# A change to a kernel

A Trainium2 kernel in Tile for eight cores. Each change is traced through the code before it is run; then its result is given, and at the end why.

## The inputs

From the reference program:

~~~python
D_MODEL = 1024
BATCH = 1
SEQ = 512
DEPTH = 2
A_HEADS = 4
A_NOPE = 64
A_ROPE = 32
A_V = 64
Q_LORA = 192
KV_LORA = 128
ROPE_THETA = 10000.0
B_HEADS = 4
B_DIM = 64
DILATED_PATTERNS = ((128, 1), (512, 4), (2048, 16))
DIL_BLOCK = 128
C_HEADS = 4
C_DIM = 64
IDX_HEADS = 8
IDX_DIM = 32
IDX_TOPK_MAX = 256
D_HEADS = 4
D_QK = 32
D_V = 64
BRANCH_WIDTH = 256
MIX_WIDTH = 4 * BRANCH_WIDTH
NUM_BUCKETS = 32
MAX_DISTANCE = 2048
BIAS_HEADS = B_HEADS + C_HEADS + D_HEADS
Q_BLOCK = 128
NEG_INF = -1e30
EPS = 1e-6
SPLIT_SIZES = (
    Q_LORA, KV_LORA, A_ROPE, BRANCH_WIDTH,
    BRANCH_WIDTH, BRANCH_WIDTH, BRANCH_WIDTH, BRANCH_WIDTH,
    BRANCH_WIDTH, BRANCH_WIDTH, BRANCH_WIDTH, IDX_HEADS * IDX_DIM, IDX_DIM, IDX_HEADS, BRANCH_WIDTH,
    2 * D_HEADS * D_QK, 2 * D_HEADS * D_QK, D_HEADS * D_V, BRANCH_WIDTH,
)
IN_COLS = sum(SPLIT_SIZES)
kernel_name = "hybrid_mla_dilated_dsa_diff_parallel_heads"
_drawn_inputs = setup_float32
def setup_float32(seed: int = 0) -> dict:
    key = jax.random.key(0)
    ks = jax.random.split(key, 12)
    nrm = jax.random.normal
    return {
        "x": nrm(ks[0], (BATCH, SEQ, D_MODEL), jnp.float32),
        "w_in": nrm(ks[1], (DEPTH, D_MODEL, IN_COLS), jnp.float32) * D_MODEL ** -0.5,
        "w_out": nrm(ks[2], (DEPTH, MIX_WIDTH, D_MODEL), jnp.float32) * MIX_WIDTH ** -0.5,
        "norm_pre": 1.0 + 0.05 * nrm(ks[3], (DEPTH, D_MODEL), jnp.float32),
        "norm_post": 1.0 + 0.05 * nrm(ks[4], (DEPTH, D_MODEL), jnp.float32),
        "mla_q_norm": 1.0 + 0.05 * nrm(ks[5], (DEPTH, Q_LORA), jnp.float32),
        "mla_kv_norm": 1.0 + 0.05 * nrm(ks[6], (DEPTH, KV_LORA), jnp.float32),
        "mla_w_uq": nrm(ks[7], (DEPTH, Q_LORA, A_HEADS * (A_NOPE + A_ROPE)), jnp.float32) * Q_LORA ** -0.5,
        "mla_w_ukv": nrm(ks[8], (DEPTH, KV_LORA, A_HEADS * (A_NOPE + A_V)), jnp.float32) * KV_LORA ** -0.5,
        "diff_lambda": 0.1 * nrm(ks[9], (DEPTH, 4, D_QK), jnp.float32),
        "diff_subln": 1.0 + 0.05 * nrm(ks[10], (DEPTH, D_V), jnp.float32),
        "rel_bias": 0.5 * nrm(ks[11], (NUM_BUCKETS, BIAS_HEADS), jnp.float32),
    }
def setup_float32(seed=0):
    import zlib
    import numpy as np
    out = dict(_drawn_inputs(seed))
    spreads = {}
    factors = {'mla_q_norm': 3.823}
    for name, (base, spread) in spreads.items():
        noise = np.random.default_rng([zlib.crc32(name.encode()), seed]).standard_normal(out[name].shape)
        drawn = base * np.exp(spread * noise) if base else spread * noise
        out[name] = jnp.asarray(drawn.astype(out[name].dtype))
    for name, factor in factors.items():
        out[name] = (out[name] * factor).astype(out[name].dtype)
    return out
def setup_inputs():
    return {k: jnp.asarray(v).astype(jnp.bfloat16) for k, v in setup_float32(0).items()}
~~~

## The kernel

This version passes the check below. Parts that the changes do not touch are left out, as marked.

~~~python
import math
import numpy as np
import ml_dtypes
from concourse import mybir
import concourse.bass as bass
ALU = mybir.AluOpType
ACT = mybir.ActivationFunctionType
AX = mybir.AxisListType.X
F32 = mybir.dt.float32
BF16 = mybir.dt.bfloat16
NEG = -1e30
EPS = 1e-6
BUCKET_START = [0, 1, 2, 3, 4, 5, 6, 7, 8, 9, 10, 11, 12, 13, 14, 15, 16, 22, 30, 40, 54, 73, 99, 134, 182, 246, 332, 450]
FL = 1024
FC = 640
NR = 4
def input_shard_spec():
    return {
        "x": (None, ("core_b", "hbm", "core_a"), None),
        "mla_w_uq": (None, None, ("core_b", "hbm")),
        "mla_w_ukv": (None, None, ("core_b", "hbm")),
    }
def _bf(a):
    return np.ascontiguousarray(a).astype(ml_dtypes.bfloat16)
def _consts():
# ... lines 26 to 31 left out
    mult = (d <= 128).astype(np.int64) + (d % 4 == 0) + (d % 16 == 0)
# ... lines 33 to 42 left out
    eye = np.eye(128, dtype=np.float32)
# ... lines 44 to 46 left out
    dup = np.tile(np.eye(64, dtype=np.float32), (2, 2))
# ... lines 48 to 77 left out
    return _bf(np.tile(cmask.reshape(8, 1, 64, 512), (1, 2, 1, 1)).reshape(1024, 512)), _bf(e), _bf(sel), _bf(np.concatenate([eye, flip, dup], 1)), rk.reshape(512, 128), rq.reshape(128, 256), small
def kernel(tc, ins, outs):
# ... lines 80 to 82 left out
    RG = [list(range(8))]
    ccm, ce, csel, ceye, crk, crq, csm = _consts()
    ccm = nc.inline_tensor(ccm, "c_cm")
    ce, csel, ceye = nc.inline_tensor(ce, "c_e"), nc.inline_tensor(csel, "c_sel"), nc.inline_tensor(ceye, "c_eye")
# ... lines 87 to 89 left out
    with (
# ... lines 91 to 99 left out
        tc.tile_pool(name="dr", bufs=1, space=bass.MemoryType.DRAM) as dr,
        tc.manual_schedule(),
    ):
        def mm_ps():
            return pmm.tile([128, 512], F32, name="mm")
        def tp_ps():
            return ptp.tile([128, 4, 128], F32, name="tp")
        def sm_ps():
            return po.tile([128, 512], F32, name="o")
        dma = nc.sync.dma_start
        adma = nc.scalar.dma_start
        def halves(t, src):
            for c in range(2):
                dma(out=t[64 * c:64 * c + 64, :], in_=src[c])
        h_sb = cst.tile([128, 512], F32, name="h_sb")
        xb = cst.tile([128, 512], BF16, name="xb")
        small = cst.tile([128, 228], F32, name="small")
        pairf = small[:, 64:192]
        epsb = small[:, 29:30]
        eye = cst.tile([128, 384], BF16, name="eye")
        ident, flip, dup = eye[:, 0:128], eye[:, 128:256], eye[:, 256:384]
        gpre, gpost = [None, None], [None, None]
        def gain(dst, src, L, nm, q):
            a = cst.tile([128, 512], BF16, name=f"{nm}{L}")
            for c in range(2):
                q(out=a[64 * c:64 * c + 64, :], in_=src[L, 512 * c:512 * c + 512].partition_broadcast(64))
            dst[L] = a
        W1, WK4, W2, WKR, WT, WUQ, WUKV, GB, GQ, WO, WC = ([None, None] for _ in range(11))
        wv = [w_in[L, :, :].rearrange("(k p) n -> p k n", p=128) for L in range(2)]
        def load_w1(L):
            w1 = wp.tile([128, 8, 296], BF16, name="w1")
            dma(out=w1[:, :, 256:296], in_=wv[L][:, :, 2656:2696])
            for i in range(2):
                dma(out=w1[:, 4 * i:4 * i + 4, 0:256], in_=wv[L][:, 4 * i:4 * i + 4, 2400:2656])
            W1[L] = w1
        def prep_w1(L):
            wk4 = wp.tile([128, 8, 4, 32], BF16, name="wk4")
            for i in range(4):
                (nc.vector if L == 0 and i % 2 else nc.gpsimd).tensor_copy(wk4[:, :, i, :], W1[L][:, :, 256:288])
            WK4[L] = wk4
        def load_w2(L):
            w2 = wp.tile([128, 8, 352], BF16, name="w2")
            for i in range(2):
                dma(out=w2[:, 4 * i:4 * i + 4, :], in_=wv[L][:, 4 * i:4 * i + 4, 0:352])
            W2[L] = w2
        def load_gq(L, q):
            gqb = wp.tile([128, 4], BF16, name="gqb")
            for i, n in ((0, 128), (1, 64)):
                q(out=gqb[0:n, i:i + 1], in_=ins["mla_q_norm"][L, 128 * i:128 * i + n].unsqueeze(1))
            q(out=gqb[:, 2:3], in_=ins["mla_kv_norm"][L, :].unsqueeze(1))
            GB[L] = gqb
        def load_sub(L):
            for c in range(2):
                dma(out=GB[L][64 * c:64 * c + 64, 3:4], in_=ins["diff_subln"][L, :].unsqueeze(1))
        def prep_w2(L):
            w2, gqb = W2[L], GB[L]
            wkr = wp.tile([128, 8, 2, 64], BF16, name="wkr")
            gp = nc.gpsimd.tensor_copy
            for c in range(2):
                gp(wkr[:, :, 0, 32 * c:32 * c + 32], w2[:, :, 320:352])
                gp(wkr[:, :, 1, 32 * c:32 * c + 16], w2[:, :, 336:352])
                gp(wkr[:, :, 1, 32 * c + 16:32 * c + 32], w2[:, :, 320:336])
            gq = wp.tile([128, 4], F32, name="gq")
            gp(gq[:, 0:1], gqb[:, 0:1])
            gp(gq[0:64, 1:2], gqb[0:64, 1:2])
            gp(gq[:, 2:3], gqb[:, 2:3])
            GQ[L], WKR[L] = gq, wkr
        def load_wt(L, blocks):
            if WT[L] is None:
                WT[L] = wp.tile([128, 8, 640], BF16, name="wt")
            for c0, blk in blocks:
                dma(out=WT[L][:, :, blk * 64:blk * 64 + 64], in_=wv[L][:, :, bass.ds(c0 + 64 * hd, 64)])
        WT_QK = ((864, 0), (3208, 1), (608, 4), (2952, 5))
        WT_VG = ((1120, 2), (3464, 3), (352, 6), (1376, 7), (3720, 8), (3720, 9))
        def load_wu(L):
            wukv = wp.tile([128, 128], BF16, name="wukv")
            dma(out=wukv[:], in_=ins["mla_w_ukv"][L, :, :])
            wuq = wp.tile([128, 2, 128], BF16, name="wuq")
            for i, n in ((0, 128), (1, 64)):
                dma(out=wuq[0:n, i, 0:96], in_=ins["mla_w_uq"][L, 128 * i:128 * i + n, :])
            WUQ[L], WUKV[L] = wuq, wukv
        def prep_wu(L):
            wuq = WUQ[L]
            for i, n in ((0, 128), (1, 64)):
                nc.gpsimd.tensor_copy(wuq[0:n, i, 96:112], wuq[0:n, i, 80:96])
                nc.gpsimd.tensor_copy(wuq[0:n, i, 112:128], wuq[0:n, i, 64:80])
            nc.gpsimd.tensor_scalar(out=GQ[L][:, 3:4], in0=GB[L][:, 3:4], scalar1=0.2 + 0.6 * math.exp(-0.3 * L), scalar2=None, op0=ALU.mult)
        def load_wc(L, kv):
            if WC[L] is None:
                WC[L] = wq.tile([128, 8, 1024], BF16, name="wc")
            wc = WC[L]
            if kv:
                for i in range(4):
                    dma(out=wc[:, 2 * i:2 * i + 2, 256:768], in_=wv[L][:, 2 * i:2 * i + 2, 1888:2400])
            else:
                for i in range(2):
                    dma(out=wc[:, 4 * i:4 * i + 4, 0:256], in_=wv[L][:, 4 * i:4 * i + 4, 1632:1888])
                    dma(out=wc[:, 4 * i:4 * i + 4, 768:1024], in_=wv[L][:, 4 * i:4 * i + 4, 2696:2952])
        def load_wo(L):
            wo = wq.tile([128, 8, 1024], BF16, name="wo")
            hdn = lambda a: w_out[L, a:a + 256, :].rearrange("(h d) n -> d h n", d=64)
            for i in range(4):
                dma(out=wo[0:64, i:i + 1, :], in_=hdn(0)[:, i:i + 1, :])
                dma(out=wo[64:128, i:i + 1, :], in_=hdn(256)[:, i:i + 1, :])
            for i in range(2):
                dma(out=wo[:, 4 + i, :], in_=w_out[L, 768 + 128 * i:896 + 128 * i, :])
                dma(out=wo[:, 6 + i, :], in_=w_out[L, 512 + 128 * i:640 + 128 * i, :])
            WO[L] = wo
        for c in range(2):
            dma(out=xb[64 * c:64 * c + 64, :], in_=x[0, :, 512 * c:512 * c + 512])
        adma(out=small[:], in_=csm[:, :])
        adma(out=eye[:], in_=ceye[:, :])
        gain(gpre, ins["norm_pre"], 0, "gpre", adma)
        load_w1(0)
        pid = nc.partition_id()
        par = pid // 4
        hd = pid % 4
        e_sb = cst.tile([35, FL + FC], BF16, name="e_sb")
        dma(out=e_sb[:, 0:FL], in_=ce[:, bass.ds(64 - 64 * par, FL)])
        dma(out=e_sb[:, FL:FL + FC], in_=ce[:, bass.ds(512 - 128 * hd - 64 * par, FC)])
        rball = cst.tile([32, 12], BF16, name="rball")
        dma(out=rball[:], in_=ins["rel_bias"][:, :])
        rb = cst.tile([35, 36], BF16, name="rb")
        load_w2(0)
        cm = cst.tile([128, 512], BF16, name="cm")
        dma(out=cm[:], in_=ccm[bass.ds(256 * hd + 128 * par, 128), :])
        rk = cst.tile([128, 2, 64], F32, name="rk")
        dma(out=rk[64:128, :, :].rearrange("p a b -> p (a b)"), in_=crk[bass.ds(128 * hd + 64 * par, 64), :])
        rq = cst.tile([128, 256], F32, name="rq")
        lamp = cst.tile([128, 2, 128], BF16, name="lamp")
        tab = cst.tile([128, 5, 512], BF16, name="tab")
        tabr = wk.tile([128, 5, 512], BF16, name="tabr")
        f_dr = dr.tile([96, 576], BF16, name="f_dr")
        ones = cst.tile([128, 128], BF16, name="ones")
        nc.vector.memset(ones[:], 1.0)
        y_send = cst.tile([128, 8, 2, 64], BF16, name="y_send")
        nc.gpsimd.memset(y_send[:], 0.0)
        nc.gpsimd.tensor_copy(h_sb[:], xb[:])
        nlam = cst.tile([128, 2], F32, name="nlam")
        yn = [None]
        prep_w1(0)
        def row_rstd(src, n):
            jk = rot.tile([128, 512], BF16, name="jk")
            st = rot.tile([128, 3], F32, name="st")
            nc.scalar.activation(jk[:], src, ACT.Square, accum_out=st[:, 0:1])
            ps = sm_ps()
            nc.tensor.matmul(ps[:, 0:1], lhsT=pairf, rhs=st[:, 0:1], start=True, stop=True)
            nc.scalar.activation(st[:, 1:2], ps[:, 0:1], ACT.Ln, bias=epsb, scale=1.0 / n)
            nc.scalar.activation(st[:, 2:3], st[:, 1:2], ACT.Exp, scale=-0.5)
            return st[:, 2:3]
        def sig1(ps_ap, n, name):
            e = rot.tile([128, 512], F32, name=name)
            nc.scalar.activation(e[:, 0:n], ps_ap, ACT.Exp, scale=-1.0)
            nc.vector.tensor_scalar(out=e[:, 0:n], in0=e[:, 0:n], scalar1=1e30, scalar2=1.0, op0=ALU.min, op1=ALU.add)
            return e[:, 0:n]
        def sig2(ev):
            nc.scalar.activation(ev, ev, ACT.Ln)
            nc.scalar.activation(ev, ev, ACT.Exp, scale=-1.0)
        def layer(L, order):
            S = {}
            w1, w2 = W1[L], W2[L]
            own = {}
            cc_ = {}
            us = wk.tile([128, 8, 64], BF16, name="us")
            kia = wk.tile([128, 8, 64], BF16, name="kia")
            ut = wk.tile([128, 8, 8, 64], BF16, name="ut")
            xs = wk.tile([128, 7, 64], BF16, name="xs")
            xall = wk.tile([128, 7, 8, 64], BF16, name="xall")
            y_all = wk.tile([128, 8, 2, 64], BF16, name="y_all")
            ukeys = [ut[:, :, k, :].rearrange("a (p j) f -> a j p f", p=2) for k in range(8)]
            utq = lambda k: ut[:, bass.ds(4 * par, 4), k, :]
            def norm():
                hv = xb if L == 0 else h_sb
                rs0 = row_rstd(hv[:], 1024)
                u = wk.tile([128, 512], BF16, name="u")
                nc.vector.scalar_tensor_tensor(out=u[:], in0=hv[:], scalar=rs0, in1=gpre[L][:], op0=ALU.mult, op1=ALU.mult)
                ut_ps = ptp.tile([128, 4, 128], BF16, name="utp", tag="tp")
                for k in range(4):
                    nc.tensor.transpose(ut_ps[:, k, :], u[:, k * 128:(k + 1) * 128], ident)
                nc.vector.tensor_copy(us[:].rearrange("a (c k) f -> a k c f", c=2), ut_ps[:].rearrange("a k (c f) -> a k c f", c=2))
            def ki():
                ip = sm_ps()
                for k in range(8):
                    nc.tensor.matmul(ip[:, 0:64], lhsT=WK4[L][:, k, :, :].rearrange("a b c -> a (b c)"), rhs=us[:, k, :], start=(k == 0), stop=(k == 7))
                kio = wk.tile([128, 64], BF16, name="kio")
                nc.vector.tensor_copy(kio[:], ip[:, 0:64])
                cx = tc.collective(replica_groups=RG, shared_outs=[kia[:], ut[:], xall[:]], sems=3)
                cc = cx.__enter__()
                i0 = cc.remote_dma_broadcast_einops(kia[:], kio[:], remote_sem=cc.sems[0], repeat="R p f -> S p R f")
                i1 = cc.remote_dma_broadcast_einops(ut[:], us[:], remote_sem=cc.sems[1], repeat="R p k f -> S p R k f")
                cc.wait_inc(cc.sems[0], i0, acquire=[kia[:]])
                cc.wait_inc(cc.sems[1], i1, acquire=[ut[:]])
                cc_["x"] = (cx, cc)
            def send_x():
                cx, cc = cc_["x"]
                inc = cc.remote_dma_broadcast_einops(xall[:], xs[:], remote_sem=cc.sems[2], repeat="R p k f -> S p k R f")
                cc.wait_inc(cc.sems[2], inc, acquire=[xall[:]])
                cx.__exit__(None, None, None)
            def open_y():
                cx = tc.collective(replica_groups=RG, shared_outs=[y_all[:]], sems=1)
                cc_["y"] = (cx, cx.__enter__())
            def send_y():
                cx, cc = cc_["y"]
                inc = cc.remote_dma_broadcast_einops(y_all[:], y_send[:], remote_sem=cc.sems[0], rearrange="R p S k f -> S p R k f")
                cc.wait_inc(cc.sems[0], inc, acquire=[y_all[:]])
                cx.__exit__(None, None, None)
            def qi():
                ip = mm_ps()
# ... lines 308 to 310 left out
                own["qi"] = wk.tile([128, 2, 64], BF16, name="qi")
                nc.scalar.copy(own["qi"][:].rearrange("a b c -> a (b c)"), ip[:, 0:128])
                wi_ps = mm_ps()
                for c in range(2):
                    for k in range(8):
                        nc.tensor.matmul(wi_ps[64 * c:64 * c + 64, 0:4], lhsT=us[:, k, :], rhs=w1[:, k, 288 + c:296:2], start=(k == 0), stop=(k == 7))
                s5 = wk.tile([128, 4], F32, name="s5")
                aw = wk.tile([128, 4], F32, name="aw")
                nc.vector.tensor_scalar(out=s5[:], in0=wi_ps[:, 0:4], scalar1=0.0, scalar2=0.5, op0=ALU.is_ge, op1=ALU.subtract)
                nc.vector.tensor_tensor(out=aw[:], in0=wi_ps[:, 0:4], in1=s5[:], op=ALU.mult)
                dg = wk.tile([128, 4, 128], BF16, name="dg")
                for i in range(4):
                    nc.vector.tensor_scalar(out=dg[:, i, :], in0=dup, scalar1=s5[:, i:i + 1], scalar2=None, op0=ALU.mult)
                own["aw"], own["dg"] = aw, dg
            def proj_own(ps, o, m, c, w, a):
                for k in range(8):
                    nc.tensor.matmul(ps[o:o + m, c:c + 64], lhsT=w[:, k, a:a + m], rhs=us[:, k, :], start=(k == 0), stop=(k == 7))
            def oa1():
                ap_ = mm_ps()
                wkr = WKR[L][:].rearrange("a k t f -> a k (t f)")
                proj_own(ap_, 0, 128, 0, w2, 192)
                proj_own(ap_, 0, 128, 64, w2, 0)
                proj_own(ap_, 0, 64, 128, w2, 128)
                proj_own(ap_, 64, 64, 128, wkr, 0)
                proj_own(ap_, 64, 64, 192, wkr, 64)
                own["ap"] = ap_
            def oa2():
                ap_ = own["ap"]
                sqx = wk.tile([128, 192], BF16, name="sqx")
                nc.scalar.activation(sqx[:], ap_[:, 0:192], ACT.Square)
                ms = sm_ps()
                nc.tensor.matmul(ms[:, 0:64], lhsT=ones[:], rhs=sqx[:, 0:64], start=True, stop=True)
                nc.tensor.matmul(ms[:, 64:128], lhsT=ones[:], rhs=sqx[:, 64:128], start=True, stop=False)
                nc.tensor.matmul(ms[:, 64:128], lhsT=ones[0:64, :], rhs=sqx[0:64, 128:192], start=False, stop=True)
                rsx = wk.tile([128, 128], F32, name="rsx")
                nc.scalar.activation(rsx[:, 0:64], ms[:, 0:64], ACT.Ln, bias=epsb, scale=1.0 / 128)
                nc.scalar.activation(rsx[:, 64:128], ms[:, 64:128], ACT.Ln, bias=epsb, scale=1.0 / 192)
                nc.scalar.activation(rsx[:], rsx[:], ACT.Exp, scale=-0.5)
                own["rsx"] = rsx
            def oa3():
                ap_, rsx, gq = own["ap"], own["rsx"], GQ[L]
                t1 = rot.tile([128, 2, 64], F32, name="t1")
                nc.vector.tensor_tensor(out=t1[64:128], in0=ap_[64:128, 128:256].rearrange("a (b c) -> a b c", b=2), in1=rk[64:128], op=ALU.mult)
                nc.vector.scalar_tensor_tensor(out=xs[:, 0, :], in0=ap_[:, 0:64], scalar=gq[:, 2:3], in1=rsx[:, 0:64], op0=ALU.mult, op1=ALU.mult)
                nc.vector.scalar_tensor_tensor(out=xs[:, 1, :], in0=ap_[:, 64:128], scalar=gq[:, 0:1], in1=rsx[:, 64:128], op0=ALU.mult, op1=ALU.mult)
                nc.vector.scalar_tensor_tensor(out=xs[0:64, 2, :], in0=ap_[0:64, 128:192], scalar=gq[0:64, 1:2], in1=rsx[0:64, 64:128], op0=ALU.mult, op1=ALU.mult)
                nc.vector.tensor_tensor(out=xs[64:128, 2, :], in0=t1[64:128, 0, :], in1=t1[64:128, 1, :], op=ALU.add)
            def oc():
                cp = mm_ps()
                for i in range(4):
                    proj_own(cp, 0, 128, 64 * i, WC[L], 256 + 128 * i)
                nc.scalar.copy(xs[:, 3:7, :].rearrange("a b c -> a (b c)"), cp[:, 0:256])
            def cq1():
                cp = mm_ps()
                for i in range(2):
                    proj_own(cp, 0, 128, 64 * i, WC[L], 128 * i)
                    proj_own(cp, 0, 128, 128 + 64 * i, WC[L], 768 + 128 * i)
                qc = wk.tile([128, 2, 64], BF16, name="qc")
                nc.scalar.mul(qc[:].rearrange("a b c -> a (b c)"), cp[:, 0:128], 0.125)
                own["qc"], own["cp"] = qc, cp
                own["sgc"] = sig1(cp[:, 128:256], 128, "sg")
            def cq2():
                sig2(own["sgc"])
                gC = wk.tile([128, 128], F32, name="gC")
                nc.vector.tensor_tensor(out=gC[:], in0=own["cp"][:, 128:256], in1=own["sgc"], op=ALU.mult)
                own["gC"] = gC
            def logits():
                kin = kia[:].rearrange("a (p j) f -> a j p f", p=2)
                rl = wk.tile([128, 4, 512], BF16, name="rl")
                for i in range(4):
                    l_ps = mm_ps()
                    for c in range(2):
                        r = 32 * ((2 * i + c) % 4)
                        nc.tensor.matmul(l_ps[64 * c:64 * c + 64, :], lhsT=own["qi"][r:r + 32, i // 2, :], rhs=kin[r:r + 32], start=True, stop=True)
                    if i % 2 == 0:
                        nc.scalar.activation(rl[:, i, :], l_ps[:], ACT.Relu, scale=own["aw"][:, i:i + 1])
                    else:
                        nc.vector.tensor_scalar(out=rl[:, i, :], in0=l_ps[:], scalar1=own["aw"][:, i:i + 1], scalar2=0.0, op0=ALU.mult, op1=ALU.max)
                own["rl"] = rl
            def score():
                sc_ps = mm_ps()
                for i in range(4):
                    nc.tensor.matmul(sc_ps[:], lhsT=own["dg"][:, i, :], rhs=own["rl"][:, i, :], start=(i == 0), stop=(i == 3))
                own["sc_ps"] = sc_ps
            T = {}
            def init():
                sc_ps = own["sc_ps"]
                sc = wk.tile([128, 512], F32, name="sc")
                scb = wk.tile([128, 512], BF16, name="scb")
                mx = wk.tile([128, 4], F32, name="mx")
# ... lines 401 to 404 left out
                dk = wk.tile([128, 16], F32, name="dk")
                nc.vector.tensor_scalar(out=dk[:], in0=small[:, 0:16], scalar1=mx[:, 2:3], scalar2=None, op0=ALU.mult)
                th = rot.tile([128, 3], F32, name="th")
                nc.vector.tensor_scalar(out=th[:], in0=dk[:, 0:3], scalar1=mx[:, 1:2], scalar2=None, op0=ALU.add)
                T.update(lo=mx[:, 1:2], th=th, dk=dk, sc=sc, scb=scb)
            def rc_(i):
                th, scb, dk, lo = T["th"], T["scb"], T["dk"], T["lo"]
                ct = rot.tile([128, 3], F32, name="ct")
                ja = rot.tile([128, 512], BF16, name="ja")
                nc.scalar.activation(ja[:], scb[:], ACT.Sign, scale=-1.0, bias=th[:, 2:3], accum_out=ct[:, 2:3])
                for c in range(2):
                    jd = rot.tile([128, 512], BF16, name="jd")
                    nc.vector.tensor_scalar(out=jd[:], in0=scb[:], scalar1=th[:, c:c + 1], scalar2=None, op0=ALU.is_lt, op1=ALU.add, accum_out=ct[:, c:c + 1])
                pre = rot.tile([128, 4], F32, name="pre")
                if i < NR - 1:
                    nc.vector.tensor_scalar(out=pre[:, 0:3], in0=dk[:, 4 * i + 4:4 * i + 7], scalar1=lo, scalar2=None, op0=ALU.add)
                else:
                    nc.vector.tensor_tensor(out=pre[:, 0:1], in0=dk[:, 4 * i + 3:4 * i + 4], in1=lo, op=ALU.add)
                gg = rot.tile([128, 3], BF16, name="gg")
                nc.vector.tensor_tensor(out=gg[:], in0=ct[:], in1=small[:, 16:19], op=ALU.is_le)
                n_ps = sm_ps()
                for c in range(3):
                    nc.tensor.matmul(n_ps[:, 0:1], lhsT=dup, rhs=gg[:, c:c + 1], start=(c == 0), stop=(c == 2))
                T.update(pre=pre, n=n_ps)
            def rt_(i):
                pre, n_ps, dk, lo = T["pre"], T["n"], T["dk"], T["lo"]
                dl = dk[:, 4 * i + 3:4 * i + 4]
                th = rot.tile([128, 3], F32, name="th")
                if i < NR - 1:
                    nc.vector.scalar_tensor_tensor(out=th[:], in0=n_ps[:, 0:1].to_broadcast([128, 3]), scalar=dl, in1=pre[:, 0:3], op0=ALU.mult, op1=ALU.add)
                    lo2 = rot.tile([128, 1], F32, name="lo")
                    nc.vector.scalar_tensor_tensor(out=lo2[:], in0=n_ps[:, 0:1], scalar=dl, in1=lo, op0=ALU.mult, op1=ALU.add)
                    T["lo"] = lo2[:]
                else:
                    nc.vector.scalar_tensor_tensor(out=th[:, 0:1], in0=n_ps[:, 0:1], scalar=dl, in1=pre[:, 0:1], op0=ALU.mult, op1=ALU.add)
                T["th"] = th
            def f1():
                hb = wk.tile([128, 512], BF16, name="hb")
                gc = wk.tile([128, 1], F32, name="gc")
                nc.vector.tensor_scalar(out=hb[:], in0=T["scb"][:], scalar1=T["th"][:, 0:1], scalar2=None, op0=ALU.is_ge, op1=ALU.add, accum_out=gc[:])
                yy = wk.tile([128, 512], F32, name="yy")
                nc.vector.scalar_tensor_tensor(out=yy[:], in0=hb[:], scalar=-3e38, in1=T["sc"][:], op0=ALU.mult, op1=ALU.add)
                zz = rot.tile([128, 8], F32, name="zz")
                nc.vector.tensor_scalar(out=zz[:], in0=small[:, 20:28], scalar1=gc[:], scalar2=127.5, op0=ALU.add, op1=ALU.is_ge)
                T.update(yy=yy, zz=zz)
            def f2():
                m8 = rot.tile([128, 8], F32, name="m8")
                nc.vector.max(out=m8[:], in_=T["yy"][:])
                nc.vector.scalar_tensor_tensor(out=m8[:], in0=T["zz"][:], scalar=3.2e38, in1=m8[:], op0=ALU.mult, op1=ALU.add)
                nc.vector.match_replace(out=T["yy"][:], in_to_replace=m8[:], in_values=T["yy"][:], imm_value=-3e38)
            def f3():
                msk = wk.tile([128, 512], BF16, name="msk")
                nc.vector.tensor_scalar(out=msk[:].rearrange("a (p j f) -> a j p f", p=2, j=4), in0=T["yy"][:].rearrange("a (j p f) -> a j p f", p=2, j=4), scalar1=-2e38, scalar2=NEG, op0=ALU.is_gt, op1=ALU.mult)
                own["msk"] = msk
            k_bd = wk.tile([128, 512], BF16, name="k_bd")
            q_bd = wk.tile([128, 256], BF16, name="q_bd")
            gate = wk.tile([128, 512], F32, name="gate")
            def keys(nm, a, k0, k1):
                if k0 == 0:
                    own[nm] = mm_ps()
                for k in range(k0, k1):
                    nc.tensor.matmul(own[nm][:], lhsT=WT[L][:, k, a:a + 128], rhs=ukeys[k], start=(k == 0), stop=(k == 7))
            def kb2():
                keys("kb", 0, 4, 8)
                nc.scalar.copy(k_bd[:], own["kb"][:])
            def qb():
                ps = mm_ps()
                for k in range(8):
                    nc.tensor.matmul(ps[:, 0:256], lhsT=WT[L][:, k, 256:384], rhs=utq(k), start=(k == 0), stop=(k == 7))
                nc.scalar.activation(q_bd[:], ps[:, 0:256], ACT.Identity, scale=small[:, 28:29])
            def vb2():
                keys("vb", 128, 4, 8)
                vt = wk.tile([128, 512], BF16, name="vt")
                nc.scalar.copy(vt[:], own["vb"][:])
                own["vt"] = vt
            def vb3():
                t_ps = ptp.tile([128, 4, 128], BF16, name="vtp", tag="tp")
                for j in range(4):
                    nc.tensor.transpose(t_ps[:, j, :], own["vt"][:, j * 128:(j + 1) * 128], ident)
                v = wk.tile([128, 4, 128], BF16, name="v_bd")
                nc.vector.tensor_copy(v[:], t_ps[:])
                own["v_bd"] = v
            def g1():
                ps = mm_ps()
                for i, a in enumerate((384, 512)):
                    for k in range(8):
                        nc.tensor.matmul(ps[:, 256 * i:256 * i + 256], lhsT=WT[L][:, k, a:a + 128], rhs=utq(k), start=(k == 0), stop=(k == 7))
                own["g"] = ps
                own["sg"] = sig1(ps[:], 512, "sg")
            def g2():
                sig2(own["sg"])
                nc.vector.tensor_tensor(out=gate[:], in0=own["g"][:], in1=own["sg"], op=ALU.mult)
            def softmax(s_ps, n, bias, l_ap, pr):
                s_sb = rot.tile([128, 512], F32, name="s_sb")
                nm = rot.tile([128, 1], F32, name="nm")
                nc.vector.tensor_tensor_reduce(out=s_sb[:, 0:n], in0=s_ps[:, 0:n], in1=bias, scale=-1.0, scalar=3e38, op0=ALU.add, op1=ALU.min, accum_out=nm[:])
                nc.scalar.activation(pr[:, 0:n], s_sb[:, 0:n], ACT.Exp, scale=-1.0, bias=nm[:], accum_out=l_ap)
            PR, LL, RR = {}, {}, {}
            def sm(b, t):
                q, k, br = {"B": (q_bd[0:64], k_bd[0:64], 1), "D": (q_bd[64:96], k_bd[64:96], 2), "E": (q_bd[96:128], k_bd[96:128], 2),
                            "A": (own.get("q_a"), own.get("k_a"), 0)}[b]
                if t == 0:
                    PR[b] = wk.tile([128, 768], BF16, name="pr" + b)
                    LL[b] = wk.tile([128, 2], F32, name="l" + b)
                    RR[b] = wk.tile([128, 2], F32, name="r" + b)
                n = 256 * (t + 1)
                s_ps = mm_ps()
                nc.tensor.matmul(s_ps[:, 0:n], lhsT=q[:, t * 128:(t + 1) * 128], rhs=k[:, 0:n], start=True, stop=True)
                softmax(s_ps, n, tab[:, br, 512 - n:512], LL[b][:, t:t + 1], PR[b][:, 256 * t:256 * t + n])
            def rec(b):
                nc.vector.reciprocal(RR[b][:], LL[b][:])
                if b == "E":
                    nc.vector.tensor_scalar(out=RR[b][:], in0=RR[b][:], scalar1=nlam[:, L:L + 1], scalar2=None, op0=ALU.mult)
            def diag(r_ap):
                d = rot.tile([128, 128], BF16, name="diag", bufs=4)
                nc.gpsimd.tensor_scalar(out=d[:], in0=ident, scalar1=r_ap, scalar2=None, op0=ALU.mult)
                return d
            PT = {}
            own["o"] = None
            def wa(bs, t):
                n = 2 * (t + 1)
                t_ps = tp_ps()
# ... lines 527 to 530 left out
                pt = rot.tile([128, 4, 128], BF16, name="pt", bufs=3)
# ... lines 532 to 536 left out
            def wb(bs, t):
                if own["o"] is None:
                    own["o"] = pout.tile([128, 512], F32, name="ops")
                n = 2 * (t + 1)
                v = {"A": lambda j: own["v_a"][:, j, :], "B": lambda j: own["v_bd"][:, j, 0:64], "DE": lambda j: own["v_bd"][:, j, 64:128]}[bs]
                c0 = 128 * t + (256 if bs == "DE" else 0)
                for j in range(n):
                    for o in {"A": (0,), "B": (64,), "DE": (0, 64)}[bs]:
                        nc.tensor.matmul(own["o"][o:o + 64, c0:c0 + 128], lhsT=v(j), rhs=PT[bs, t][:, j, :], start=(j == 0), stop=(j == n - 1))
            def dn1():
                sqd = rot.tile([64, 256], BF16, name="sqd")
                nc.scalar.activation(sqd[:], own["o"][0:64, 256:512], ACT.Square)
                ms = mm_ps()
                nc.tensor.matmul(ms[:, 0:256], lhsT=ones[0:64, :], rhs=sqd[:], start=True, stop=True)
                rs = rot.tile([128, 256], F32, name="rs")
                nc.scalar.activation(rs[:], ms[:, 0:256], ACT.Ln, bias=epsb, scale=1.0 / 64)
                nc.scalar.activation(rs[:], rs[:], ACT.Exp, scale=-0.5)
                nc.gpsimd.tensor_tensor(out=rs[:], in0=rs[:], in1=gate[:, 256:512], op=ALU.mult)
                own["rs"] = rs
            def dn2():
                nc.vector.scalar_tensor_tensor(out=y_send[:, bass.ds(4 * par, 4), 1, :], in0=own["o"][:, 256:512].rearrange("a (j f) -> a j f", j=4), scalar=GQ[L][:, 3:4], in1=own["rs"][:].rearrange("a (j f) -> a j f", j=4), op0=ALU.mult, op1=ALU.mult)
            def yab():
                nc.vector.tensor_tensor(out=y_send[:, bass.ds(4 * par, 4), 0, :], in0=own["o"][:, 0:256].rearrange("a (j f) -> a j f", j=4), in1=gate[:, 0:256].rearrange("a (j f) -> a j f", j=4), op=ALU.mult)
            def ka():
                k_a = wk.tile([128, 512], BF16, name="k_a")
                nc.gpsimd.tensor_copy(k_a[64:128, :].rearrange("a (h p x) -> a h p x", h=2, p=2), xall[64:128, 2, :, :].rearrange("a (p h b) f -> a h p (b f)", p=2, h=2))
                ps = mm_ps()
                nc.tensor.matmul(ps[0:64, :], lhsT=WUKV[L][:, 0:64], rhs=xall[:, 0, :, :].rearrange("a (p h b) f -> a h p (b f)", p=2, h=2), start=True, stop=True)
                nc.scalar.copy(k_a[0:64, :], ps[0:64, :])
                own["k_a"] = k_a
            def qa():
                q_a = wk.tile([128, 256], BF16, name="q_a")
                ps = mm_ps()
                for i, n in ((0, 128), (1, 64)):
                    nc.tensor.matmul(ps[:, 0:256], lhsT=WUQ[L][0:n, i, 0:128], rhs=xall[0:n, 1 + i, bass.ds(4 * par, 4), :], start=(i == 0), stop=(i == 1))
                nc.vector.tensor_tensor(out=q_a[64:128, :], in0=ps[64:128, 0:256], in1=rq[64:128, :], op=ALU.mult)
                nc.scalar.mul(q_a[0:64, :], ps[0:64, 0:256], 96 ** -0.5)
                own["q_a"] = q_a
            def va():
                v_a = wk.tile([128, 4, 64], BF16, name="v_a")
                ps = mm_ps()
                for j, r0 in enumerate((0, 4, 2, 6)):
                    nc.tensor.matmul(ps[:, j * 64:(j + 1) * 64], lhsT=xall[:, 0, r0:r0 + 2, :].rearrange("a b f -> a (b f)"), rhs=WUKV[L][:, 64:128], start=True, stop=True)
                nc.scalar.copy(v_a[:].rearrange("p a b -> p (a b)"), ps[:, 0:256])
                own["v_a"] = v_a
            def vc(g):
                t_ps = ptp.tile([128, 4, 128], BF16, name="vtp", tag="tp")
                for j in range(4):
                    nc.tensor.transpose(t_ps[:, j, :], xall[:, 5 + g, 2 * j:2 * j + 2, :].rearrange("a b f -> a (b f)"), ident)
                v = wk.tile([128, 4, 128], BF16, name=f"vc{g}")
                nc.vector.tensor_copy(v[:], t_ps[:])
                own[f"vc{g}"] = v
            def cs1(g):
                s_ps = mm_ps()
                for c in range(2):
                    nc.tensor.matmul(s_ps[64 * c:64 * c + 64, :], lhsT=own["qc"][64 * c:64 * c + 64, g, :], rhs=xall[64 * c:64 * c + 64, 3 + g, :, :], start=True, stop=False)
                nc.tensor.matmul(s_ps[:], lhsT=ident, rhs=own["msk"][:], start=False, stop=True)
                if g == 0:
                    own["prC"] = wk.tile([128, 2, 512], BF16, name="prC")
                    own["lc"] = wk.tile([128, 4], F32, name="lc")
                    own["yC"] = wk.tile([128, 2, 64], BF16, name="yC")
                softmax(s_ps, 512, tab[:, 3 + g, :], own["lc"][:, g:g + 1], own["prC"][:, g, :])
            def cs2(g):
                nc.vector.reciprocal(own["lc"][:, 2 + g:3 + g], own["lc"][:, g:g + 1])
                d = rot.tile([128, 128], BF16, name="diagc")
                nc.vector.tensor_scalar(out=d[:], in0=ident, scalar1=own["lc"][:, 2 + g:3 + g], scalar2=None, op0=ALU.mult)
                t_ps = tp_ps()
                for j in range(4):
                    nc.tensor.matmul(t_ps[:, j, :], lhsT=own["prC"][:, g, 128 * j:128 * j + 128], rhs=d[:], start=True, stop=True)
                pt = rot.tile([128, 4, 128], BF16, name="pt", bufs=3)
# ... lines 607 to 612 left out
            def cs3(g):
                oc_ = mm_ps()
                for j in range(4):
                    for c in range(2):
                        nc.tensor.matmul(oc_[64 * c:64 * c + 64, 0:64], lhsT=own[f"vc{g}"][:, j, 64 * c:64 * c + 64], rhs=PT["C", g][:, j, 64 * c:64 * c + 64], start=(j == 0), stop=(j == 3))
                nc.vector.tensor_tensor(out=own["yC"][:, g, :], in0=oc_[:, 0:64], in1=own["gC"][:, 64 * g:64 * g + 64], op=ALU.mult)
            def outp(i0, i1):
                if i0 == 0:
                    yq = wk.tile([128, 6, 64], BF16, name="yq")
                    nc.vector.tensor_copy(yq[:, 0:4, :], y_all[:, bass.ds(4 * par, 4), 0, :])
                    for c in range(2):
                        a = slice(64 * c, 64 * c + 64)
                        cp = nc.vector.tensor_copy if c else nc.scalar.copy
                        cp(yq[a, 4:6, :], y_all[a, bass.ds(4 * par, 4), 1, :].rearrange("a (i t) f -> a t i f", t=2)[:, c])
                    own["yq"] = yq
                    own["ops"] = pout.tile([128, 512], F32, name="ops")
                for i in range(i0, i1):
                    for c in range(2):
                        nc.tensor.matmul(own["ops"][64 * c:64 * c + 64, :], lhsT=own["yq"][:, i, :] if i < 6 else own["yC"][:, i - 6, :], rhs=WO[L][:, i, 512 * c:512 * c + 512], start=(i == 0), stop=(i == 7))
            def post():
                rs2 = row_rstd(own["ops"][:], 1024)
                y = wk.tile([128, 512], F32, name="yn")
                nc.vector.scalar_tensor_tensor(out=y[:], in0=own["ops"][:], scalar=rs2, in1=gpost[L][:], op0=ALU.mult, op1=ALU.mult)
                if L == 0:
                    nc.vector.tensor_tensor(out=h_sb[:], in0=h_sb[:], in1=y[:], op=ALU.add)
                yn[0] = y
            def tabf():
# ... lines 640 to 643 left out
                f_sb = cst.tile([96, 576], BF16, name="f_sb")
# ... lines 645 to 650 left out
                nc.scalar.copy(f_sb[:, 0:512], fp[0:96, 0:512])
                adma(out=f_dr[:], in_=f_sb[:])
            def gath(c):
                v = f_dr[:]
                for j in range(2):
                    if not c:
                        src = bass.AP(v.tensor, v.offset + 32 * j * 576, [[1, 64], [576, 3], [1, 512]])
                        dma(out=tabr[64 * j:64 * j + 64, 0:3, :], in_=src)
                    else:
                        src = bass.AP(v.tensor, v.offset + (64 + j) * 576, [[1, 64], [2 * 576, 2], [1, 512]])
                        dma(out=tabr[64 * j:64 * j + 64, 3:5, :], in_=src)
            def tb(b):
                fp = mm_ps()
                nc.tensor.matmul(fp[:], lhsT=flip, rhs=tabr[:, b, :], start=True, stop=True)
                if b in (1, 2):
                    nc.scalar.copy(tab[:, b, :], fp[:])
                elif b == 0:
                    for h in range(2):
                        nc.scalar.copy(tab[:, 0, 256 * h:256 * h + 256].rearrange("a (p b f) -> a b p f", p=2, b=2),
                                       fp[:, 256 * h:256 * h + 256].rearrange("a (b p f) -> a b p f", p=2, b=2))
                else:
                    nc.scalar.copy(tab[:, b, :].rearrange("a (p j f) -> a j p f", p=2, j=4), fp[:].rearrange("a (j p f) -> a j p f", p=2, j=4))
            def lam():
                for M in range(2):
                    li = 0.8 - 0.6 * math.exp(-0.3 * M)
                    pr = rot.tile([128, 2, 32], F32, name="lpr")
                    sm_ = rot.tile([128, 2], F32, name="lsm")
                    lv = lamp[:, M, :].rearrange("p (a b c) -> p a b c", a=2, b=2)
                    nc.vector.tensor_tensor(out=pr[:], in0=lv[:, :, 0, :], in1=lv[:, :, 1, :], op=ALU.mult)
                    nc.vector.tensor_reduce(out=sm_[:], in_=pr[:], axis=AX, op=ALU.add)
                    nc.scalar.activation(sm_[:], sm_[:], ACT.Exp)
                    nc.vector.tensor_tensor(out=nlam[:, M:M + 1], in0=sm_[:, 1:2], in1=sm_[:, 0:1], op=ALU.subtract)
                    nc.vector.tensor_scalar(out=nlam[:, M:M + 1], in0=nlam[:, M:M + 1], scalar1=-li, scalar2=None, op0=ALU.add)
            def ld1():
                load_wu(0)
                load_wc(0, True)
            def ld2():
                gath(False)
                load_wt(0, WT_QK)
                gath(True)
                load_wt(0, WT_VG)
                load_wc(0, False)
                dma(out=rq[64:128, :], in_=crq[bass.ds(64 * par, 64), :])
                load_sub(0)
                dma(out=lamp[:].rearrange("p a b -> p (a b)"), in_=ins["diff_lambda"][:, :, :].flatten().partition_broadcast(128))
                load_wo(0)
                gain(gpost, ins["norm_post"], 0, "gpost", dma)
                gain(gpre, ins["norm_pre"], 1, "gpre", dma)
                load_w1(1)
                load_w2(1)
                load_gq(1, dma)
                load_sub(1)
                load_wt(1, WT_QK + WT_VG)
                load_wu(1)
                gain(gpost, ins["norm_post"], 1, "gpost", dma)
            def ld3():
                load_wc(1, True)
                load_wc(1, False)
            def ld4():
                load_wo(1)
            def pw2():
                prep_w2(L)
            def pwu():
                prep_wu(L)
            def gqld():
                load_gq(0, adma)
            F = dict(norm=norm, ki=ki, qi=qi, oa1=oa1, oa2=oa2, oa3=oa3, oc=oc, X=send_x, cq1=cq1, cq2=cq2, logits=logits, score=score, init=init,
                     f1=f1, f2=f2, f3=f3, kb1=lambda: keys("kb", 0, 0, 4), kb2=kb2, qb=qb, vb1=lambda: keys("vb", 128, 0, 4), vb2=vb2, vb3=vb3,
                     g1=g1, g2=g2, dn1=dn1, dn2=dn2, yab=yab, ka=ka, qa=qa, va=va, Yo=open_y, Y=send_y, post=post, tabf=tabf, lam=lam,
                     o6=lambda: outp(0, 6), o8=lambda: outp(6, 8), ld1=ld1, ld2=ld2, ld3=ld3, ld4=ld4, pw2=pw2, pwu=pwu, gqld=gqld)
            for i in range(NR):
                F[f"r{i}c"] = lambda i=i: rc_(i)
                F[f"r{i}t"] = lambda i=i: rt_(i)
            for b in "ABDE":
                F["R" + b] = lambda b=b: rec(b)
                for t in range(2):
                    F[f"{b}{t}"] = lambda b=b, t=t: sm(b, t)
            for bs in ("A", "B", "DE"):
                for t in range(2):
                    F[f"wa{bs}{t}"] = lambda bs=bs, t=t: wa(bs, t)
                    F[f"wb{bs}{t}"] = lambda bs=bs, t=t: wb(bs, t)
            for g in range(2):
                F[f"vc{g}"] = lambda g=g: vc(g)
                for i, f in enumerate((cs1, cs2, cs3)):
                    F[f"C{i + 1}{g}"] = lambda g=g, f=f: f(g)
            for b in range(5):
                F[f"tb{b}"] = lambda b=b: tb(b)
            for s in order.split():
                F[s]()
        layer(0, '''
            norm gqld ki ld1 pw2 qi tabf ld2 logits score init
            r0c oa1 r0t oa2
            r1c oc r1t oa3 X pwu
            r2c kb1 r2t kb2
            r3c qb tb1 r3t f1 tb2
            B0 B1 D0 D1 f2 E0 E1 RB RD lam RE
            Yo ka qa va vb1 tb0 f3 vb2 g1 vb3 A0 A1 waB0 waB1 g2 tb3 wbB0 wbB1 waDE0 waDE1 cq1 wbDE0 wbDE1 RA waA0 dn1 waA1 wbA0 wbA1 yab dn2 Y
            ld3 cq2 tb4 vc0 vc1 C10 C11 C20 C30 C21 o6 C31 o8 post
        ''')
        prep_w1(1)
        prep_w2(1)
        prep_wu(1)
        layer(1, '''
            norm ki ld4 qi oa1 oa2 oa3 oc X cq1 logits kb1 cq2 score kb2 init
            r0c qb r0t
            r1c B0 B1 vb1 r1t
            r2c D0 D1 vb2 RB r2t
            r3c E0 E1 vb3 waB0 RD r3t
            f1 g1 Yo waB1 RE wbB0 ka wbB1 qa f2 waDE0 va g2 A0 waDE1 A1 f3 wbDE0 wbDE1 RA waA0 dn1 waA1 vc0 wbA0 wbA1 yab dn2 Y
            vc1 C10 C11 C20 C30 C21 o6 C31 o8 post
        ''')
        yn = yn[0]
        for q in range(2):
            cs = slice(256 * q, 256 * q + 256)
            ho = wk.tile([128, 256], BF16, name=f"ho{q}")
            nc.vector.tensor_tensor(out=ho[:], in0=h_sb[:, cs], in1=yn[:, cs], op=ALU.add)
            hall = wk.tile([128, 8, 256], BF16, name=f"hall{q}", tag="ut" if q else "xall")
            with tc.collective(replica_groups=RG, shared_outs=[hall[:]], sems=1) as cc:
                (recv,) = cc.sems
                inc = cc.remote_dma_broadcast_einops(hall[:], ho[:], remote_sem=recv, repeat="R p f -> S p R f")
                cc.wait_inc(recv, inc, acquire=[hall[:]])
            for p in range(2):
                for c in range(2):
# ... lines 774 to 777 left out
~~~

## The check

Each version is built for the chip and then run in the instruction-level simulator with its race detector on. The run must end, and the outputs must be finite and agree with the reference within bounds. A version can fail by a data race, a semaphore race, a deadlock, NaN or inf, wrong values, a read of memory that it has not written, or a refusal by the build. The simulator fills memory that was never written with NaN and refuses most reads of bytes that still belong to an earlier tile. Tile gives a tile its slot at its first write; tiles of one tag take their slots in the order in which the code first writes them, while other ready work may be reordered; a deadlock over slots is found when the kernel is built.

## Change 1, to the kernel above

~~~diff
--- before.py
+++ after.py
@@ -207,9 +207,9 @@
             WO[L] = wo
         for c in range(2):
             dma(out=xb[64 * c:64 * c + 64, :], in_=x[0, :, 512 * c:512 * c + 512])
+        gain(gpre, ins["norm_pre"], 0, "gpre", nc.gpsimd.dma_start)
         adma(out=small[:], in_=csm[:, :])
-        adma(out=eye[:], in_=ceye[:, :])
-        gain(gpre, ins["norm_pre"], 0, "gpre", adma)
+        dma(out=eye[:], in_=ceye[:, :])
         load_w1(0)
         pid = nc.partition_id()
         par = pid // 4
@@ -227,6 +227,8 @@
         dma(out=rk[64:128, :, :].rearrange("p a b -> p (a b)"), in_=crk[bass.ds(128 * hd + 64 * par, 64), :])
         rq = cst.tile([128, 256], F32, name="rq")
         lamp = cst.tile([128, 2, 128], BF16, name="lamp")
+        dma(out=lamp[:].rearrange("p a b -> p (a b)"), in_=ins["diff_lambda"][:, :, :].flatten().partition_broadcast(128))
+        load_gq(0, dma)
         tab = cst.tile([128, 5, 512], BF16, name="tab")
         tabr = wk.tile([128, 5, 512], BF16, name="tabr")
         f_dr = dr.tile([96, 576], BF16, name="f_dr")
@@ -286,10 +288,12 @@
                 cx = tc.collective(replica_groups=RG, shared_outs=[kia[:], ut[:], xall[:]], sems=3)
                 cc = cx.__enter__()
                 i0 = cc.remote_dma_broadcast_einops(kia[:], kio[:], remote_sem=cc.sems[0], repeat="R p f -> S p R f")
+                cc.wait_inc(cc.sems[0], i0, acquire=[kia[:]])
+                cc_["x"] = (cx, cc)
+            def send_u():
+                cx, cc = cc_["x"]
                 i1 = cc.remote_dma_broadcast_einops(ut[:], us[:], remote_sem=cc.sems[1], repeat="R p k f -> S p R k f")
-                cc.wait_inc(cc.sems[0], i0, acquire=[kia[:]])
                 cc.wait_inc(cc.sems[1], i1, acquire=[ut[:]])
-                cc_["x"] = (cx, cc)
             def send_x():
                 cx, cc = cc_["x"]
                 inc = cc.remote_dma_broadcast_einops(xall[:], xs[:], remote_sem=cc.sems[2], repeat="R p k f -> S p k R f")
@@ -338,6 +342,9 @@
                 ap_ = own["ap"]
                 sqx = wk.tile([128, 192], BF16, name="sqx")
                 nc.scalar.activation(sqx[:], ap_[:, 0:192], ACT.Square)
+                own["sqx"] = sqx
+            def oa2b():
+                sqx = own["sqx"]
                 ms = sm_ps()
                 nc.tensor.matmul(ms[:, 0:64], lhsT=ones[:], rhs=sqx[:, 0:64], start=True, stop=True)
                 nc.tensor.matmul(ms[:, 64:128], lhsT=ones[:], rhs=sqx[:, 64:128], start=True, stop=False)
@@ -359,6 +366,9 @@
                 cp = mm_ps()
                 for i in range(4):
                     proj_own(cp, 0, 128, 64 * i, WC[L], 256 + 128 * i)
+                own["ocp"] = cp
+            def oc2():
+                cp = own["ocp"]
                 nc.scalar.copy(xs[:, 3:7, :].rearrange("a b c -> a (b c)"), cp[:, 0:256])
             def cq1():
                 cp = mm_ps()
@@ -517,7 +527,7 @@
                     nc.vector.tensor_scalar(out=RR[b][:], in0=RR[b][:], scalar1=nlam[:, L:L + 1], scalar2=None, op0=ALU.mult)
             def diag(r_ap):
                 d = rot.tile([128, 128], BF16, name="diag", bufs=4)
-                nc.gpsimd.tensor_scalar(out=d[:], in0=ident, scalar1=r_ap, scalar2=None, op0=ALU.mult)
+                nc.vector.tensor_scalar(out=d[:], in0=ident, scalar1=r_ap, scalar2=None, op0=ALU.mult)
                 return d
             PT = {}
             own["o"] = None
@@ -551,9 +561,9 @@
                 rs = rot.tile([128, 256], F32, name="rs")
                 nc.scalar.activation(rs[:], ms[:, 0:256], ACT.Ln, bias=epsb, scale=1.0 / 64)
                 nc.scalar.activation(rs[:], rs[:], ACT.Exp, scale=-0.5)
-                nc.gpsimd.tensor_tensor(out=rs[:], in0=rs[:], in1=gate[:, 256:512], op=ALU.mult)
                 own["rs"] = rs
             def dn2():
+                nc.vector.tensor_tensor(out=own["rs"][:], in0=own["rs"][:], in1=gate[:, 256:512], op=ALU.mult)
                 nc.vector.scalar_tensor_tensor(out=y_send[:, bass.ds(4 * par, 4), 1, :], in0=own["o"][:, 256:512].rearrange("a (j f) -> a j f", j=4), scalar=GQ[L][:, 3:4], in1=own["rs"][:].rearrange("a (j f) -> a j f", j=4), op0=ALU.mult, op1=ALU.mult)
             def yab():
                 nc.vector.tensor_tensor(out=y_send[:, bass.ds(4 * par, 4), 0, :], in0=own["o"][:, 0:256].rearrange("a (j f) -> a j f", j=4), in1=gate[:, 0:256].rearrange("a (j f) -> a j f", j=4), op=ALU.mult)
@@ -683,16 +693,19 @@
                     nc.vector.tensor_scalar(out=nlam[:, M:M + 1], in0=nlam[:, M:M + 1], scalar1=-li, scalar2=None, op0=ALU.add)
             def ld1():
                 load_wu(0)
+                WC[0] = wq.tile([128, 8, 1024], BF16, name="wc")
+                nc.vector.memset(WC[0][:, 0, 256:258], 0.0)
                 load_wc(0, True)
             def ld2():
                 gath(False)
                 load_wt(0, WT_QK)
                 gath(True)
+            def ld2b():
+                nc.vector.memset(WT[0][:, 0, 128:130], 0.0)
                 load_wt(0, WT_VG)
                 load_wc(0, False)
                 dma(out=rq[64:128, :], in_=crq[bass.ds(64 * par, 64), :])
                 load_sub(0)
-                dma(out=lamp[:].rearrange("p a b -> p (a b)"), in_=ins["diff_lambda"][:, :, :].flatten().partition_broadcast(128))
                 load_wo(0)
                 gain(gpost, ins["norm_post"], 0, "gpost", dma)
                 gain(gpre, ins["norm_pre"], 1, "gpre", dma)
@@ -712,12 +725,10 @@
                 prep_w2(L)
             def pwu():
                 prep_wu(L)
-            def gqld():
-                load_gq(0, adma)
             F = dict(norm=norm, ki=ki, qi=qi, oa1=oa1, oa2=oa2, oa3=oa3, oc=oc, X=send_x, cq1=cq1, cq2=cq2, logits=logits, score=score, init=init,
                      f1=f1, f2=f2, f3=f3, kb1=lambda: keys("kb", 0, 0, 4), kb2=kb2, qb=qb, vb1=lambda: keys("vb", 128, 0, 4), vb2=vb2, vb3=vb3,
                      g1=g1, g2=g2, dn1=dn1, dn2=dn2, yab=yab, ka=ka, qa=qa, va=va, Yo=open_y, Y=send_y, post=post, tabf=tabf, lam=lam,
-                     o6=lambda: outp(0, 6), o8=lambda: outp(6, 8), ld1=ld1, ld2=ld2, ld3=ld3, ld4=ld4, pw2=pw2, pwu=pwu, gqld=gqld)
+                     o6=lambda: outp(0, 6), o8=lambda: outp(6, 8), ld1=ld1, ld2=ld2, ld3=ld3, ld4=ld4, pw2=pw2, pwu=pwu, U=send_u, oa2b=oa2b, oc2=oc2, ld2b=ld2b)
             for i in range(NR):
                 F[f"r{i}c"] = lambda i=i: rc_(i)
                 F[f"r{i}t"] = lambda i=i: rt_(i)
@@ -738,20 +749,19 @@
             for s in order.split():
                 F[s]()
         layer(0, '''
-            norm gqld ki ld1 pw2 qi tabf ld2 logits score init
-            r0c oa1 r0t oa2
-            r1c oc r1t oa3 X pwu
-            r2c kb1 r2t kb2
-            r3c qb tb1 r3t f1 tb2
-            B0 B1 D0 D1 f2 E0 E1 RB RD lam RE
-            Yo ka qa va vb1 tb0 f3 vb2 g1 vb3 A0 A1 waB0 waB1 g2 tb3 wbB0 wbB1 waDE0 waDE1 cq1 wbDE0 wbDE1 RA waA0 dn1 waA1 wbA0 wbA1 yab dn2 Y
-            ld3 cq2 tb4 vc0 vc1 C10 C11 C20 C30 C21 o6 C31 o8 post
+            norm ki ld1 pw2 U qi tabf ld2 lam logits oa1 oa2 score oa2b init
+            r0c oc oa3 r0t
+            r1c oc2 X pwu ld2b r1t
+            r2c tb1 tb2 r2t
+            r3c kb1 kb2 qb r3t f1 Yo ka qa va tb0
+            f2 A0 A1 B0 B1 RA waA0 f3 waA1 D0 D1 vb1 E0 E1 vb2 RB waB0 waB1 vb3 RD RE wbA0 wbA1 waDE0 wbB0 wbB1 waDE1 g1 wbDE0 wbDE1 dn1 g2 yab dn2 Y
+            ld3 tb3 tb4 cq1 vc0 vc1 C10 C11 cq2 C20 C30 C21 o6 C31 o8 post
         ''')
         prep_w1(1)
         prep_w2(1)
         prep_wu(1)
         layer(1, '''
-            norm ki ld4 qi oa1 oa2 oa3 oc X cq1 logits kb1 cq2 score kb2 init
+            norm ki U ld4 qi oa1 oa2 oa2b oa3 oc oc2 X cq1 logits kb1 cq2 score kb2 init
             r0c qb r0t
             r1c B0 B1 vb1 r1t
             r2c D0 D1 vb2 RB r2t
~~~

### Trace

1. The hunks, in the diff's order.
 - Preamble: `gpre` of layer 0 moves to `nc.gpsimd.dma_start`; `eye` moves to the sync queue.
 - `lamp` and `load_gq(0, dma)` are loaded in the preamble; they touch `lamp` and `gqb` columns 0 to 2.
 - `ki` keeps the `kia` broadcast on `sems[0]`; a new `send_u` holds the `ut` broadcast on `sems[1]`.
 - `oa2` is cut after `sqx`; `oa2b` holds the `ms` matmuls and `rsx`.
 - `oc` is cut after the matmuls; `oc2` copies `cp` to `xs[:, 3:7, :]`.
 - `diag` goes from gpsimd to vector. The `rs`-times-`gate` product goes from gpsimd in `dn1` to vector in `dn2`.
 - `ld1` allocates `WC[0]` and memsets `[:, 0, 256:258]`.
 - `ld2` ends after `gath(True)`; `ld2b` memsets `WT[0][:, 0, 128:130]` and does the remaining loads, `load_sub(0)` among them.
 - `gqld` goes; `U`, `oa2b`, `oc2` and `ld2b` join `F`.
 - Both order strings change, layer 0 heavily.

2. Preamble loads. `eye` and `small` are still written before `norm` reads `ident`, `pairf` and `epsb`. `gain` with gpsimd writes all 128 rows in two halves of 64, bf16 to bf16, so no cast arises. `norm` reads `gpre[0]` later. These close on program order, from which Tile derives the waits.

3. `load_gq(0, dma)`. It writes `gqb[0:128, 0:1]`, `gqb[0:64, 1:2]` and `gqb[:, 2:3]`, and sets `GB[0]`. `pw2` runs after `ki ld1` and reads `gqb[:, 0:1]`, `gqb[0:64, 1:2]` and `gqb[:, 2:3]`. Every byte read there has been written. Column 3 is not written by this function; step 9 takes that up.

4. `lamp` and `lam`. `lam` now runs after `ld2`, while the load of `lamp` sits in the preamble. Outside `lam`, `nlam` is read first in `rec("E")`, at `RE`, far later. The move from `ld2` loses no writer.

5. `U`. Layer 0 runs `norm ki ld1 pw2 U`; layer 1 runs `ki U`. `cc_["x"]` is set at the end of `ki`, so `send_u` finds it. `sems[0]`, `sems[1]` and `sems[2]` each get one broadcast and one wait per collective, and the block is left in `send_x`, after both. The first reader of `ut` is `kb1` in layer 0, after `X`; in layer 1 it is `kb1` after `X` too. `Yo` opens after `X` in both. Could a wait on one semaphore be met by another's increments? Each wait names its own semaphore and its own increment, so no.

6. The split projections. `sqx` crosses under `own["sqx"]`; `oa2b` runs before `oa3` in both layers, and `oa3` reads `own["rsx"]`. In layer 0 the order is `oa1 oa2 score oa2b init r0c oc oa3 r0t r1c oc2 X`. `xs` slots 0 to 2 are written in `oa3`, slots 3 to 6 in `oc2`, both before `X`. Live "mm" tiles peak at `ap`, `sc_ps` and `ocp`. Does `oc` waiting for a slot close a cycle? With `sc_ps` read in `init`, before `oc`, only `ap` is still held when `oc` allocates. `oa3` needs `rsx` and `ap`, neither of which comes from `oc`, so there is no cycle. The pool's size is in the left-out lines 91 to 99, so the exact slot count cannot be given.

7. Engine moves. `diag` reads `ident` and an fp32 `[128, 1]` scalar from SBUF on vector: legal. `own["rs"]` is set in `dn1` after the Exp; `dn2` multiplies it in place by `gate`, SBUF against SBUF, both starting at partition 0. Layer 0 runs `g1 wbDE0 wbDE1 dn1 g2 yab dn2`, so `g2` writes `gate` before `yab` and `dn2` read it. Layer 1 has `g2` before `dn1`. Closed by that order.

8. The memsets. `WC[0][:, 0, 256:258]` is inside columns 256:768, which `load_wc(0, True)` then writes; `WC[0]` is not `None`, so no second tile is made. `WT[0][:, 0, 128:130]` is in block 2, columns 128:192, which entry `(1120, 2)` of `WT_VG` overwrites. `WT[0]` exists from `WT_QK` in `ld2`. The zeros are overwritten before `vb1` reads them. `qb` reads columns 256:384, blocks 4 and 5, from `WT_QK`; `kb1` reads blocks 0 and 1. `g1` and `vb1` come after `ld2b`. `rq` is loaded in `ld2b`, before `qa`.

9. Another item of `ld2b` is `load_sub(0)`, which does `dma(out=GB[L][64 * c:64 * c + 64, 3:4], ...)`. Who reads column 3 first? `prep_wu` does: `nc.gpsimd.tensor_scalar(out=GQ[L][:, 3:4], in0=GB[L][:, 3:4], scalar1=0.2 + 0.6 * math.exp(-0.3 * L), ...)`. It runs as `pwu`. The new layer 0 line is `r1c oc2 X pwu ld2b r1t`, so `pwu` stands before `ld2b`. In the former order `ld2` stood on the first line and `pwu` followed `X` on the third, so the writer came first.

10. Does any other line write `GB[0][:, 3:4]` before `pwu`? `load_gq(0, dma)` writes columns 0, 1 and 2 only. `gqb` has no memset. `prep_w2(0)` writes `gq`, not `gqb`. `load_sub(0)` is called nowhere else. For layer 1, `load_sub(1)` is in layer 0's `ld2b` and `prep_wu(1)` runs after `layer(0, ...)`, so that pair is in order.

11. Can scheduling save it? Tile takes dependencies from the traced order. The read is traced first, so the later DMA into column 3 becomes a write after a read and must wait for the read. The late write is therefore held behind the gpsimd read. All 128 partitions of the column are read as never written. It is not a race, because the order is enforced, only the wrong way round.

12. Consequence if the read were let through: the fill is NaN, 0.8 times NaN goes to `GQ[0][:, 3:4]`, `dn2` uses it as its scalar, and `y_send` plane 1 carries NaN through `send_y` to every core. So NaN would follow from the same read.

13. The layer 0 tail: `tb0` is before `A0`, `tb1 tb2` before `B0` and `D0`, `tb3 tb4` before `C10`. `ka qa va` follow `X`. `cq1` comes before `C10`, which reads `own["qc"]`; `cq2` comes before `C30`, which reads `own["gC"]`. `f3` comes before `C10`. No further missing writer shows there. `cs2`, `init` and `tabf` are partly left out and decide nothing here.

14. Weighing. The only fault found is the read of `GB[0][:, 3:4]` in `pwu` ahead of `load_sub(0)` in `ld2b`. It is certain on every schedule and on all eight cores. The read of unwritten memory is met first, with NaN as its sequel. The forecast is a failure by a read of memory that was never written.

Verdict before the run: it reads memory that it has not written, or goes out of bounds (chance of passing: 3 in 100).

### Result

The version read memory that it had not written, or went out of bounds.

~~~text
concourse.bass_interp.WorkerFailure: Worker process crashed during simulation: 1 (exit code 1), 2 (exit code 1), 3 (exit code 1), 4 (exit code 1), 5 (exit code 1), 6 (exit code 1), 7 (exit code 1), 8 (exit code 1)
Worker 1 raised RuntimeError: Attempt to read data for sbuf tensor gqb_164 (id: 20) accessed memory that's uninitialized
(The other workers' errors are in this exception's `raised`, and on stderr.)
~~~

## Trying a fix

Steps 9 and 10 found this fault: `gqb_164` is `GB[0]`, whose column 3 `pwu` reads before `load_sub(0)` in `ld2b` writes it. The writer must be traced before `pwu`; the preamble, beside `load_gq(0, dma)`, does this and leaves the order string and the split of `ld2` alone.

~~~diff
--- before.py
+++ after.py
@@ -230,4 +230,5 @@
         dma(out=lamp[:].rearrange("p a b -> p (a b)"), in_=ins["diff_lambda"][:, :, :].flatten().partition_broadcast(128))
         load_gq(0, dma)
+        load_sub(0)
         tab = cst.tile([128, 5, 512], BF16, name="tab")
         tabr = wk.tile([128, 5, 512], BF16, name="tabr")
@@ -706,5 +707,4 @@
                 load_wc(0, False)
                 dma(out=rq[64:128, :], in_=crq[bass.ds(64 * par, 64), :])
-                load_sub(0)
                 load_wo(0)
                 gain(gpost, ins["norm_post"], 0, "gpost", dma)
~~~

Both halves of column 3 are now written right after `GB[0]` is set, so `prep_wu(0)` gets a traced writer for all 128 rows. The two loads only move earlier on the sync queue, and no tile or semaphore is added. The failing version already built, so a slot deadlock is unlikely. What remains is a value fault or a race in the reordered layer 0 that the early stop hid; none shows in the printed lines. Chance of passing: 88 in 100.

The patched version passed the check.

The pass confirms that the late `load_sub(0)` was the only fault the check could find; the patched version was not run on a chip. The patch cures it: the `diff_subln` gain is now written before `pwu` reads it. It gives up only the late place of two small loads on the sync queue. Standing `pwu` after `ld2b` in the order string would also put writer before reader; no run tested that.

## Why change 1 failed

The rule: Tile derives waits from the traced order, so a write traced after a read is held behind it and cannot supply it. Before the change `ld2`, which held `load_sub(0)`, stood two lines ahead of `pwu`.

A chip would be harmed too (not run): it would scale whatever bytes the column held into `GQ[0][:, 3:4]`, and `dn2` multiplies the diff branch of `y_send` by it.

The trace in hindsight. The forecast was right, by the right cause. Step 9 decided it, and steps 10 and 11, which shut out the other writers and the scheduler, hold. Step 6 itself says that the pool size is unseen, so its closure of the deadlock rested on left-out lines. The patched version leaves those orders alone and passed, which settles that doubt for the simulator. Step 6 is false in "Live "mm" tiles peak at `ap`, `sc_ps` and `ocp`": `init`, the only printed user of `sc_ps` after `score`, stands before `oc`, as the step goes on to say, so at most two of the three are held at once. Step 12's NaN sequel was never reached.

To carry over. When a loader function is split or its call moved in an order string, list every column each remaining piece writes and find the first reader of each in the new order, including small side loads such as a gain column.
